# A change to a kernel

A Trainium2 kernel in Tile. Each change is traced through the code before it is run; then its result is given, and at the end why.

## The inputs

From the reference program:

~~~python
D_MODEL = 1024
BATCH = 1
SEQ = 256
DEPTH = 2
CHUNK = 64
N_MEM = 256
ROPE_THETA = 10000.0
LN_EPS = 1e-5
POOL_GROUPS = 4
POOL_GROUP_DIM = 128
POOL_WINDOWS = (2, 4, 8, 16)
POOL_WIDTH = POOL_GROUPS * POOL_GROUP_DIM
ATT_HEADS = 8
ATT_HEAD_DIM = 64
ATT_WIDTH = ATT_HEADS * ATT_HEAD_DIM
IDX_HEADS = 8
IDX_HEAD_DIM = 64
TOPK_MAX = 256
Q_BLOCK = 128
MEM_HEADS = 4
MEM_HEAD_DIM = 128
MEM_WIDTH = MEM_HEADS * MEM_HEAD_DIM
N_BRANCH = 3
BRANCH_WIDTH = 512
IN_WIDTHS = (POOL_WIDTH, ATT_WIDTH, ATT_WIDTH, ATT_WIDTH, IDX_HEADS * IDX_HEAD_DIM,
             IDX_HEAD_DIM, IDX_HEADS, MEM_WIDTH, N_BRANCH * D_MODEL)
D_IN = sum(IN_WIDTHS)
N_EXPERTS = 16
N_GROUPS = 4
EXPERTS_PER_GROUP = N_EXPERTS // N_GROUPS
TOP_K_EXPERTS = 2
GROUP_SCORE_TOPK = 2
D_EXPERT = 512
MOE_BLOCK = 128
DN_ALPHA = (2 * DEPTH) ** 0.25
DN_BETA = (8 * DEPTH) ** -0.25
kernel_name = 'hybrid_pool_dsa_mem_moe_deepnorm'
_drawn_inputs = setup_inputs
def setup_inputs(seed: int = 0) -> dict:
    key = jax.random.key(seed)
    ks = jax.random.split(key, 20)
    f32 = jnp.float32
    nrm = lambda k, shape, scale: jax.random.normal(k, shape, f32) * scale
    return {
        'x': nrm(ks[0], (BATCH, SEQ, D_MODEL), 1.0),
        'mem': nrm(ks[1], (BATCH, N_MEM, D_MODEL), 1.0),
        'positions': jnp.broadcast_to(jnp.arange(SEQ, dtype=jnp.int32)[None], (BATCH, SEQ)),
        'w_in': nrm(ks[2], (DEPTH, D_MODEL, D_IN), D_MODEL ** -0.5),
        'b_in': nrm(ks[3], (DEPTH, D_IN), 0.02),
        'pool_w': nrm(ks[4], (DEPTH, POOL_GROUPS, POOL_GROUP_DIM, POOL_GROUP_DIM), POOL_GROUP_DIM ** -0.5),
        'pool_scale': 1.0 + nrm(ks[5], (DEPTH, POOL_WIDTH), 0.02),
        'w_mem_kv': nrm(ks[6], (DEPTH, D_MODEL, 2 * MEM_WIDTH), D_MODEL ** -0.5),
        'w_br': nrm(ks[7], (DEPTH, N_BRANCH, BRANCH_WIDTH, D_MODEL), DN_BETA * BRANCH_WIDTH ** -0.5),
        'w_out': nrm(ks[8], (DEPTH, D_MODEL, D_MODEL), DN_BETA * D_MODEL ** -0.5),
        'ln1_g': 1.0 + nrm(ks[9], (DEPTH, D_MODEL), 0.02),
        'ln1_b': nrm(ks[10], (DEPTH, D_MODEL), 0.02),
        'w_router': nrm(ks[11], (D_MODEL, N_EXPERTS), D_MODEL ** -0.5),
        'router_bias': nrm(ks[12], (N_EXPERTS,), 0.01),
        'w1': nrm(ks[13], (DEPTH, N_EXPERTS, D_MODEL, D_EXPERT), D_MODEL ** -0.5),
        'w3': nrm(ks[14], (DEPTH, N_EXPERTS, D_MODEL, D_EXPERT), D_MODEL ** -0.5),
        'w2': nrm(ks[15], (DEPTH, N_EXPERTS, D_EXPERT, D_MODEL), DN_BETA * D_EXPERT ** -0.5),
        'ln2_g': 1.0 + nrm(ks[16], (DEPTH, D_MODEL), 0.02),
        'ln2_b': nrm(ks[17], (DEPTH, D_MODEL), 0.02),
    }
def setup_inputs(seed=0):
    import zlib
    import numpy as np
    out = dict(_drawn_inputs(seed))
    spreads = {}
    factors = {'b_in': 3.962, 'pool_scale': 6.046}
    for name, (base, spread) in spreads.items():
        noise = np.random.default_rng([zlib.crc32(name.encode()), seed]).standard_normal(out[name].shape)
        drawn = base * np.exp(spread * noise) if base else spread * noise
        out[name] = __import__('jax').numpy.asarray(drawn.astype(out[name].dtype))
    for name, factor in factors.items():
        out[name] = (out[name] * factor).astype(out[name].dtype)
    return out
~~~

## The kernel

This version passes the check below. Parts that the changes do not touch are left out, as marked.

~~~python
import math
from contextlib import ExitStack
import numpy as np
import concourse.bacc as _bacc
import concourse.bass as bass
import concourse.tile as tile
from concourse import mybir
from concourse.bass_utils import run_bass_kernel_spmd
F32 = mybir.dt.float32
F32R = mybir.dt.float32r
BF = mybir.dt.bfloat16
I32 = mybir.dt.int32
U32 = mybir.dt.uint32
AF = mybir.ActivationFunctionType
OP = mybir.AluOpType
AX = mybir.AxisListType
PSUM = bass.MemoryType.PSUM
D = 1024
T = 256
NL = 2
NE = 16
CAP = 64
ALPHA = float((2 * NL) ** 0.25)
EPS = 1e-5
WINDOWS = (2, 4, 8, 16)
LOOK = 2
BACK = 2.0
POLL = 2
GLIM = 2.6
VLIM = 1.0
TOL = 0.0
HOOK = None
C_ID, C_RK, C_FIX, C_I4, C_SGN, C_INVF, C_TRI, C_N = 0, 128, 192, 256, 260, 261, 262, 390
P_BC, P_PS, P_LN, P_RB, P_WR, P_N = 0, 90, 98, 162, 178, 306
B_IQ, B_Q, B_K, B_MQ, B_U, B_G, B_IKW, NB = 0, 4, 8, 12, 16, 20, 44, 45
class Clock:
    WAIT = 0.15
    def __init__(self):
        self.c = {e: 0.0 for e in "PVAG"}
        self.w, self.r, self.banks = {}, {}, {}
    @staticmethod
    def _key(a):
        ap = a.ap
        lo = a.offset % ap[0][0]
        return a.tensor.name, lo, lo + sum((c - 1) * st for st, c in ap[1:]) + 1
    @staticmethod
    def _size(a):
        n = 1
        for _, c in a.ap[1:]:
            n *= c
        return n
    def when(self, a):
        n, lo, hi = self._key(a)
        return max([t for l, h, t in self.w.get(n, ()) if l < hi and lo < h], default=0.0)
    def now(self, e):
        return max(self.c[e], self.c["P"])
    def alloc(self, tag, bufs, t):
        b = self.banks.setdefault(tag, [None] * bufs)
        old = b[-bufs]
        n = t.tensor.name
        b.append(n)
        self.w[n] = [(0, 1 << 20, self.r.get(old, 0.0))]
        return t
    def bank(self, tag, k):
        b = self.banks.get(tag)
        if b is None:
            return 0.0
        bufs = {"pj": 2, "at": 4, "tr": 2}[tag]
        return max(self.r.get(b[len(b) - bufs + i], 0.0) for i in range(k))
    def cost(self, e, outs, ins, kind):
        if e == "P":
            o = outs[0]
            if kind == "transpose":
                return 0.115
            four = str(ins[0].dtype).endswith("float32") and str(ins[1].dtype).endswith("float32")
            if four and o.start_partition() >= 64 and ins[0].shape[-1] <= 64:
                return 0.02
            return max(64, self._size(o)) * (4 if four else 1) / 2400.0
        n = max(self._size(a) for a in outs + ins)
        if e == "V":
            return 0.07 + 1.04e-3 * n
        if e == "A":
            return 0.12 + 0.83e-3 * n
        return 0.15 + 2.1e-3 * n
    def add(self, e, outs, ins, kind):
        t = self.c[e]
        for a in ins + outs:
            t = max(t, self.when(a) + self.WAIT)
        t += self.cost(e, outs, ins, kind)
        self.c[e] = t
        for a in ins:
            n = a.tensor.name
            self.r[n] = max(self.r.get(n, 0.0), t)
        for a in outs:
            n, lo, hi = self._key(a)
            self.w[n] = [x for x in self.w.get(n, ()) if not (lo <= x[0] and x[1] <= hi)] + [(lo, hi, t)]
class Engine:
    def __init__(self, eng, key, clock):
        self.eng, self.key, self.clock = eng, key, clock
    def __getattr__(self, kind):
        f = getattr(self.eng, kind)
        def call(*args, **kw):
            aps = [a for a in args if hasattr(a, "tensor")]
            outs = [kw[k] for k in ("out", "accum_out") if k in kw]
            if "out" not in kw:
                outs.insert(0, aps.pop(0))
            ins = aps + [v for k, v in kw.items() if k not in ("out", "accum_out") and hasattr(v, "tensor")]
            self.clock.add(self.key, outs, ins, kind)
            return f(*args, **kw)
        return call
def body(tc, out, xT, xtok, memT, pos, cst, par, pw, vb, lnr, wi, wik, wm, wb, wo, w1, w3, w2):
    nc = tc.nc
    ctx = ExitStack()
    clk = Clock()
    V, S, G, PE = (Engine(e, k, clk) for e, k in ((nc.vector, "V"), (nc.scalar, "A"), (nc.gpsimd, "G"), (nc.tensor, "P")))
    ctx.enter_context(tc.manual_schedule())
    cp = ctx.enter_context(tc.tile_pool(name="cp", bufs=1))
    slots = ctx.enter_context(tc.tile_pool(name="slots", bufs=1))
    spl = ctx.enter_context(tc.tile_pool(name="spl", bufs=1))
    sm = ctx.enter_context(tc.tile_pool(name="sm", bufs=2))
    ps = ctx.enter_context(tc.tile_pool(name="ps", bufs=2, space=PSUM))
    def pj(name):
        return clk.alloc("pj", 2, ps.tile([128, 512], F32, name=name, tag="pj", bufs=2))
    def at(name):
        return clk.alloc("at", 4, ps.tile([128, 512], F32, name=name, tag="at", bufs=4))
    def tr(name):
        return clk.alloc("tr", 2, ps.tile([128, 512], F32, name=name, tag="tr", bufs=2))
    NH = 20
    fl_ = [f"H{i}" for i in range(NH)]
    held = {}
    stream = []
    live = {}
    nxt = [0]
    limit = [0]
    def take(name, shape, dt=F32):
        assert fl_, (name, sorted(held))
        h = fl_.pop(0)
        held[name] = h
        return slots.tile(shape, dt, name=name, tag=h)
    def pump():
        while nxt[0] < len(stream) and fl_ and len(live) < limit[0]:
            key, shape, src = stream[nxt[0]]
            t = take("ck_" + "_".join(map(str, key)), shape)
            nc.sync.dma_start(t, src)
            live[key] = t
            nxt[0] += 1
    def free(*names):
        for n in names:
            fl_.append(held.pop(n))
        pump()
    def ring(n):
        limit[0] = n
        pump()
    def get(*key):
        return live[key]
    def done(*key):
        live.pop(key)
        free("ck_" + "_".join(map(str, key)))
    def plan(l):
        def add(key, src, c):
            stream.append(((l,) + key, [128, src.shape[-1] // c, c], src.rearrange("p (k c) -> p k c", c=c)))
        pos_ = {"iq": 0, "q": 1, "k": 2, "v": 3, "mq": 4, "u": 5}
        order = ("iq", "ikw", "mk", "mv", "q", "k", "v", "u", "mq") if l == 0 else (
            "mk", "mv", "iq", "ikw", "q", "k", "v", "u", "mq")
        for nm in order:
            if nm == "mk" and l:
                stream.insert(len(stream) - 12, ((l, "memraw", 0), [128, 8, 256], memT.rearrange("p (k c) -> p k c", c=256)))
            if nm == "ikw":
                add((nm, 0), wik[l], 72)
            else:
                for i in range(2):
                    add((nm, i), wm[l, 2 * (nm == "mv") + i] if nm in ("mk", "mv") else wi[l, 2 * pos_[nm] + i], 256)
        for i in range(12):
            add(("g", i), wi[l, 12 + i], 256)
        for i in range(8):
            add(("wb", i), wb[l, i], 128)
        for i in range(4):
            add(("wo", i), wo[l, i], 256)
        for j in range(NE // 2):
            for nm, w in (("w1", w1), ("w3", w3), ("w2", w2)):
                c = 1024 if nm == "w2" else 512
                for hh in range(2):
                    for e in (2 * j, 2 * j + 1):
                        add((nm, e, hh), w[l, e, :, 2048 * hh:2048 * hh + 2048], c)
    for l in range(NL):
        plan(l)
    C = cp.tile([128, C_N], F32, name="C")
    P = cp.tile([128, P_N], F32, name="P")
    xt = cp.tile([128, 2, D], F32, name="xt")
    ident = C[:, C_ID:C_ID + 128]
    wr = P[:, P_WR:P_WR + 128].rearrange("p (k e) -> p k e", e=16)
    tri = cp.tile([128, 128], BF, name="tri")
    ones = cp.tile([128, 128], BF, name="ones")
    onef = cp.tile([1, 128], F32, name="onef")
    half = cp.tile([128, 2], F32, name="half")
    gs8 = cp.tile([128, 2, 8], F32, name="gs8")
    cosT = cp.tile([128, T], F32, name="cosT")
    sinT = cp.tile([128, T], F32, name="sinT")
    def bc1(a, n):
        return a.rearrange("p (o k) -> p o k", o=1).broadcast_to([128, n, a.shape[-1]])
    def bcl(a, n):
        return a.rearrange("p (k o) -> p k o", o=1).broadcast_to([128, a.shape[-1], n])
    def bias(l, b):
        return P[:, P_BC + l * NB + b:P_BC + l * NB + b + 1]
    def ln_col(l, w, k):
        o = P_LN + (l * 4 + w) * 8 + k
        return P[:, o:o + 1]
    queue = []
    chains = []
    flags = {}
    def run_chains(force=False):
        moved = True
        while moved:
            moved = False
            if not force and max(clk.c["V"], clk.c["A"]) > clk.c["P"] + BACK:
                return
            for ch in list(chains):
                r = ch[1]
                if r is not None and not ((force and r[0]) or r[1]()):
                    continue
                try:
                    ch[1] = next(ch[0])
                except StopIteration:
                    chains.remove(ch)
                moved = True
                break
    def chain(g):
        chains.append([g, None])
    def flag(*names):
        return False, lambda: all(n in flags for n in names)
    def rdy(*aps, bank=None, n=1, e="P"):
        return True, lambda: (all(clk.when(a) + clk.WAIT <= clk.now(e) + (e != "P") * TOL for a in aps)
                              and (bank is None or clk.bank(bank, n) + clk.WAIT <= clk.now(e)))
    deferred = []
    def run_deferred():
        while deferred:
            deferred.pop(0)()
    def unit(view, a, b, fn):
        queue.append((split(view, a, b), fn))
        run_deferred()
        if len(queue) > LOOK:
            step()
    def step():
        (h, lo), fn = queue.pop(0)
        fn(h, lo)
        run_chains()
    def flush():
        while queue:
            run_deferred()
            step()
        run_deferred()
    def settle(upto=None):
        while chains and upto not in flags:
            n = len(chains), clk.c["P"]
            run_chains()
            if (len(chains), clk.c["P"]) == n:
                k = [c[1] for c in chains]
                run_chains(True)
                if k == [c[1] for c in chains]:
                    assert queue
                    flush()
    def split_x(raw, nm):
        hi = take(nm + "_h", [128, 8, 256], F32R)
        lo = take(nm + "_l", [128, 8, 256], F32R)
        for q in range(4):
            qs = slice(2 * q, 2 * q + 2)
            S.copy(hi[:, qs], raw[:, qs])
            V.tensor_tensor(lo[:, qs], raw[:, qs], hi[:, qs].bitcast(F32), op=OP.subtract)
        return hi, lo
    nsplit = [0]
    nmm = [0]
    def split(view, a, b):
        r = nsplit[0] % 3
        if r == 2:
            t = slots.tile([128, 2, 1024], F32R, name="wsp", tag=held["sp3"])
        else:
            t = spl.tile([128, 2, 1024], F32R, name="wsp", tag=f"sp{r}")
        hi = t[:, 0, 0:a * b].rearrange("p (a b) -> p a b", b=b)
        lo = t[:, 1, 0:a * b].rearrange("p (a b) -> p a b", b=b)
        S.copy(hi, view)
        nsplit[0] += 1
        fast = clk.c["G"] + 2.3 < clk.c["P"] + GLIM and clk.c["V"] > clk.c["P"] + VLIM
        (G if fast else V).tensor_tensor(lo, view, hi.bitcast(F32), op=OP.subtract)
        return hi, lo
    def mm3(p, ah, al, bh, bl, first, last):
        PE.matmul(p, ah, bh, start=first, stop=False)
        PE.matmul(p, ah, bl, start=False, stop=False)
        PE.matmul(p, al, bh, start=False, stop=last)
        nmm[0] += 1
        if not last and nmm[0] % POLL == 0:
            run_chains()
    def unit_cm(l, nm, i, c, x, evac, m=128, last=False):
        ck = get(l, nm, i)
        def fn(h, lo):
            p = pj(nm)[0:m, 0:256]
            for k in range(8):
                mm3(p, h[:, k], lo[:, k], x[0][:, k], x[1][:, k], k == 0, k == 7)
            evac(p)
        unit(ck[:, :, c * m:(c + 1) * m], 8, m, fn)
        if last:
            done(l, nm, i)
    def units_cm4(l, nm, x, evac):
        for i in range(2):
            for c in range(2):
                def ev(p, b=2 * i + c):
                    evac(b, p)
                    if b == 3:
                        flags[nm] = 1
                unit_cm(l, nm, i, c, x, ev, last=c == 1)
    def units_tm(l, nm, x, evac):
        for hf in range(2):
            ck = get(l, nm, hf)
            box = []
            for u in range(2):
                def fn(h, lo, u=u, hf=hf, box=box):
                    if u == 0:
                        box.extend((at if hf else pj)(nm) for _ in range(2))
                    for i in range(2):
                        for kk in range(4):
                            k = 4 * u + kk
                            xs = slice(i * 128, (i + 1) * 128)
                            mm3(box[i][:, 0:256], x[0][:, k, xs], x[1][:, k, xs], h[:, kk], lo[:, kk], k == 0, k == 7)
                    if u == 1:
                        for i in range(2):
                            evac(i, hf, box[i][:, 0:256])
                        if hf == 1:
                            flags[nm] = 1
                unit(ck[:, 4 * u:4 * u + 4, :], 4, 256, fn)
            done(l, nm, hf)
    def swaps(s, t):
        for a, b in ((0, 32), (32, 0), (64, 96), (96, 64)):
            if a < 64:
                S.copy(s[a:a + 32], t[b:b + 32])
            else:
                V.tensor_copy(s[a:a + 32], t[b:b + 32])
                yield
    def rotate(t, s, nb):
        G.tensor_tensor(s, s, bc1(sinT, nb), op=OP.mult)
        V.tensor_tensor(t, t, bc1(cosT, nb), op=OP.mult)
        yield rdy(s, e="V")
        V.tensor_tensor(t, t, s, op=OP.add)
    def rstd_of(mv):
        ve = sm.tile([128, 2], F32, name="ve", tag="ve")
        y = sm.tile([128, 2], F32, name="yn", tag="yn")
        z = sm.tile([128, 2], F32, name="zn", tag="zn")
        V.tensor_scalar(ve, mv[:, :, 1], EPS, None, op0=OP.add)
        G.tensor_tensor(y, ve, half[:, 0:2], op=OP.pow)
        V.tensor_tensor(z, y, y, op=OP.mult)
        V.tensor_tensor(z, z, ve, op=OP.mult)
        V.tensor_scalar(z, z, -0.5, 1.5, op0=OP.mult, op1=OP.add)
        V.tensor_tensor(y, y, z, op=OP.mult)
        return y
    def load_gb(l, w):
        gb = take("gb", [128, 2, D])
        o = (l * 4 + w) * D
        nc.gpsimd.dma_start(gb, bass.AP(tensor=lnr.tensor, offset=lnr.offset + o, ap=[[0, 128], [D, 2], [1, D]]))
        return gb
    def affine_pool(gb):
        for i in range(2):
            G.tensor_tensor(xt[:, i], xt[:, i], gb[:, 0], op=OP.mult)
            G.tensor_tensor(xt[:, i], xt[:, i], gb[:, 1], op=OP.add)
        free("gb")
    def row_pairs(nm, lhs, rhs, i):
        K = 128 * (i + 1)
        done_ = {}
        def box(h):
            if h % 4 == 0:
                for d in range(2):
                    done_[h + d] = at(nm).rearrange("p (a k) -> p a k", k=256)
                for hh in range(h, h + 4):
                    r = slice((hh % 2) * 64, (hh % 2) * 64 + 64)
                    PE.matmul(done_[h + hh % 2][:, (hh - h) // 2, 0:K], lhs[r, hh // 2, i * 128:(i + 1) * 128], rhs(r, hh),
                              start=True, stop=True)
            return done_[h]
        return box
    def rope_tables(posi):
        ang = sm.tile([128, T], F32, name="ang", tag="e0")
        V.tensor_copy(ang, posi)
        V.tensor_scalar(ang, ang, rc[:, 1:2], None, op0=OP.mult)
        terms = []
        rest = 2.0 * math.pi
# ... lines 382 to 387 left out
        n = sm.tile([128, T], F32, name="n", tag="e2")
        magic = 1.5 * 2.0 ** 23
        for big in (2.0 ** 14, 1.0):
            V.tensor_scalar(n, ang, 1.0 / (2.0 * math.pi * big), magic, op0=OP.mult, op1=OP.add)
            V.tensor_scalar(n, n, magic, None, op0=OP.subtract)
            yield
            for c in terms:
                V.scalar_tensor_tensor(ang, n, -c * big, ang, op0=OP.mult, op1=OP.add)
            yield
        lim = float(np.nextafter(np.float32(math.pi), np.float32(0)))
        V.tensor_scalar(ang, ang, lim, -lim, op0=OP.min, op1=OP.max)
        S.activation(sinT, ang, AF.Sin)
        V.tensor_scalar(n, ang, math.pi / 2, -2.0 * math.pi, op0=OP.is_gt, op1=OP.mult)
        V.scalar_tensor_tensor(n, ang, math.pi / 2, n, op0=OP.add, op1=OP.add)
        V.tensor_scalar(n, n, lim, -lim, op0=OP.min, op1=OP.max)
        V.tensor_scalar(sinT, sinT, rc[:, 0:1], None, op0=OP.mult)
        S.activation(cosT, n, AF.Sin)
        flags["rope"] = 1
        yield
    posi = sm.tile([128, T], I32, name="posi", tag="e1")
    nc.sync.dma_start(posi, bass.AP(tensor=pos.tensor, offset=pos.offset, ap=[[0, 128], [1, T]]))
    rc = cp.tile([128, 2], F32, name="rc")
    nc.sync.dma_start(rc, cst[:, C_SGN:C_SGN + 2])
    xraw = take("xraw", [128, 8, 256])
    xv = xT.rearrange("p (k t) -> p k t", t=T)
    for hf in range(2):
        nc.sync.dma_start(xraw[:, 4 * hf:4 * hf + 4], xv[:, 4 * hf:4 * hf + 4])
    ring(1)
    nc.sync.dma_start(P, par)
    ring(2)
    nc.sync.dma_start(C, cst)
    ring(3)
    memraw = take("memraw", [128, 8, 256])
    nc.sync.dma_start(memraw, memT.rearrange("p (k t) -> p k t", t=T))
    ring(8)
    G.memset(ones, 1.0)
    G.memset(onef, 1.0)
    G.memset(half, -0.5)
    G.memset(gs8, -3.0e38)
    list(rope_tables(posi))
    X = {"x": split_x(xraw, "x")}
    free("xraw")
    def tables():
        yield True, lambda: clk.c["P"] > 20.0
        V.tensor_copy(tri, C[:, C_TRI:C_TRI + 128])
        nc.gpsimd.dma_start(xt, xtok.rearrange("p (i d) -> p i d", d=D))
    chain(tables())
    def begin_layer(l):
        take("sp3", [128, 2048])
        aux = take("aux", [128, 2048])
        nc.gpsimd.dma_start(aux[:, 1024:1536], bass.AP(tensor=vb.tensor, offset=vb.offset + l * 512, ap=[[0, 128], [1, 512]]))
        nc.gpsimd.dma_start(aux[:, 1536:2048], pw[l])
        return aux
    for l in range(NL):
        E = {"mem": mem_hl, "aux": next_aux} if l else {"aux": begin_layer(0)}
        def mem_units():
            mem = E["mem"]
            mkv = take("mkv", [128, 2, 4, 256])
            E["mkv"] = mkv
            units_cm4(l, "mk", mem, lambda c, p: S.copy(mkv[:, 0, c], p))
            mvv = mkv[:, 1].rearrange("p (i a) t -> p i (a t)", i=2)
            units_tm(l, "mv", mem, lambda i, hf, p: S.copy(mvv[:, i, hf * 256:(hf + 1) * 256], p))
        if l:
            mem_units()
            flush()
            settle("x")
            flags.clear()
            flags["mk"] = flags["mv"] = flags["rope"] = 1
            free("mem_h", "mem_l")
        x = X["x"]
        ring(9)
        aux = E["aux"]
        vbt = aux[:, 1024:1536]
        iqs = take("iqs", [128, 2, 4, 256])
        us = take("us", [128, 2, 4, 256])
        iq, u = iqs[:, 0], us[:, 0]
        ikw = sm.tile([72, 256], F32, name="ikw", tag="e0")
        ikt = aux[:, 0:512].rearrange("p (a t) -> p a t", t=256)
        iw = sm.tile([128, 2, 8], F32, name="iw", tag="iw", bufs=1)
        bmask = [aux[:, 512 + 256 * i:768 + 256 * i] for i in range(2)]
        def c_index():
            yield flag("iq")
            yield rdy(iq)
            yield from swaps(iqs[:, 1], iq)
            yield flag("ikw", "rope")
            yield rdy(ikw)
            for a in (0, 64):
# ... lines 475 to 487 left out
            for i in range(2):
                K = 128 * (i + 1)
                sc = bmask[i]
                box = row_pairs("idx", iq, lambda r, hh: ik[r, 0:K], i)
                for h in (0, 1, 4, 5):
                    if h % 4 == 0:
# ... lines 494 to 496 left out
                    rel = sm.tile([128, 2, 256], F32, name="rel", tag="a2", bufs=4)
                    S.activation(rel[:, :, 0:K], p[:, :, 0:K], AF.Relu)
                    yield rdy(rel, e="V")
                    for a in range(2):
                        hh = h + 2 * a
                        if hh == 0:
                            V.tensor_scalar(sc[:, 0:K], rel[:, a, 0:K], iw[:, i, hh:hh + 1], None, op0=OP.mult)
                        else:
                            V.scalar_tensor_tensor(sc[:, 0:K], rel[:, a, 0:K], iw[:, i, hh:hh + 1], sc[:, 0:K],
                                                   op0=OP.mult, op1=OP.add)
                    yield
                V.memset(sc[0:64, K - 64:K], -3.0e38)
                for r in range(8):
                    m8 = sm.tile([128, 8], F32, name="m8", tag="m8")
                    V.max(m8, sc[:, 0:K])
                    V.match_replace(sc[:, 0:K], m8, sc[:, 0:K], -3.3e38)
                    yield
                V.tensor_scalar(sc[:, 0:K], sc[:, 0:K], float(np.float32(-3.3e38)), -1.0e30,
                                op0=OP.not_equal, op1=OP.mult)
            flags["idx"] = 1
        def c_rot():
            yield flag("q")
            if l == 0:
                free("mem_h", "mem_l")
            yield rdy(q)
            yield from swaps(us[:, 1], q)
            yield rdy(us[:, 1], e="V")
            yield from rotate(q, us[:, 1], 4)
            yield flag("k")
            yield rdy(k_)
            yield from swaps(us[:, 1], k_)
            yield rdy(us[:, 1], e="V")
            yield from rotate(k_, us[:, 1], 4)
            flags["rot"] = 1
        def c_att():
            yield flag("idx", "rot", "v")
            free("iqs")
            dsa, pp, pT = E["dsa"], E["pp"], E["pT"]
            for i in range(2):
                K = 128 * (i + 1)
                nk = i + 1
                mx = sm.tile([128, 8], F32, name="mx", tag="mx")
                nm = sm.tile([128, 8], F32, name="nm", tag="nm")
                su = sm.tile([128, 8], F32, name="su", tag="su")
                box = row_pairs("s", q, lambda r, hh: k_[r, hh // 2, 0:K], i)
                for h in (0, 1, 4, 5):
                    if h % 4 == 0:
# ... lines 544 to 546 left out
                    for a in range(2):
                        hh = h + 2 * a
                        V.tensor_tensor_reduce(out=pp[:, hh, 0:K], in0=p[:, a, 0:K], in1=bmask[i][:, 0:K], scale=1.0,
                                               scalar=-3.0e38, op0=OP.add, op1=OP.max, accum_out=mx[:, hh:hh + 1])
                    yield
                V.tensor_scalar(nm, mx, -0.125, None, op0=OP.mult)
                yield rdy(nm, e="A")
                for h in range(8):
# ... lines 555 to 560 left out
                for h in range(8):
                    V.tensor_scalar(pp[:, h, 0:K], pp[:, h, 0:K], su[:, h:h + 1], None, op0=OP.mult)
                    if h % 4 == 3:
                        yield
                pTv = pT[:, 0:8 * K].rearrange("p (h b t) -> p h b t", b=nk, t=128)
                nh_ = 4 // nk
                for h in range(0, 8, nh_):
# ... lines 568 to 573 left out
                    yield rdy(p, e="A")
                    S.copy(pTv[:, h:h + nh_].rearrange("p h b t -> p (h b t)"), p)
                for hp in range(4):
                    yield rdy(pTv[:, 2 * hp:2 * hp + 2], bank="tr")
# ... lines 578 to 584 left out
                    yield rdy(p, e="A")
                    S.copy(dsa[:, 0, hp, ts_], p[:, 0:128])
                    yield rdy(dsa[:, 0, hp, ts_], e="V")
                    V.tensor_tensor(dsa[:, 1, hp, ts_], p[:, 0:128], dsa[:, 0, hp, ts_].bitcast(F32), op=OP.subtract)
            free("qk", "pp", "pT")
            flags["att"] = 1
        def c_mem():
            yield flag("mq", "mk", "mv")
# ... lines 593 to 600 left out
            for i in range(2):
                ts_ = slice(i * 128, (i + 1) * 128)
                mx = sm.tile([128, 4], F32, name="mmx", tag="mmx")
                nm = sm.tile([128, 4], F32, name="mnm", tag="mnm")
                su = sm.tile([128, 4], F32, name="msu", tag="msu")
# ... lines 606 to 680 left out
        def ev_bias(t, b0):
            return lambda c, p: S.activation(t[:, c], p, AF.Identity, bias=bias(l, b0 + c))
        units_cm4(l, "iq", x, ev_bias(iq, B_IQ))
        def ev(p):
            S.activation(ikw, p, AF.Identity, bias=bias(l, B_IKW)[0:72])
            flags["ikw"] = 1
# ... lines 687 to 706 left out
        def c_sig():
            yield flag("att", "memo")
            for b in range(0, 24, 4):
                yield False, lambda: "raw" + str(b + 3) in flags or "sig" in flags
                n = len([c for c in range(b, b + 4) if "raw" + str(c) in flags])
                if n:
                    t = gt[b // 8][:, b % 8:b % 8 + n]
                    S.activation(t, t, AF.Sigmoid)
                    yield
                if n < 4:
                    break
# ... lines 718 to 723 left out
                def ev(p, b=2 * gi + c):
                    raw = "att" not in flags or "memo" not in flags
                    S.activation(gt[b // 8][:, b % 8], p, AF.Identity if raw else AF.Sigmoid, bias=bias(l, B_G + b))
                    flags["raw" + str(b) if raw else "sig"] = 1
# ... lines 728 to 730 left out
        def begin_wb():
            free("x_h", "x_l", "aux")
            mg.extend(take("mg_" + a, [128, 8, 256], F32R) for a in "hl")
            ring(9)
            return load_gb(l, 0)
        brs = (E["pl"], E["dsa"], E["memo"])
        for c in range(8):
            ck = get(l, "wb", c)
            box = {}
            def wb_mm(h, lo, n, k0):
                p = (pj("wb") if n < 2 else tr("wb"))[:, 0:256]
                for k in range(4):
                    mm3(p, h[:, k0 + k], lo[:, k0 + k], brs[n][:, 0, k], brs[n][:, 1, k], k == 0, k == 3)
                return p
            def fa(h, lo, c=c, box=box):
                if c == 0:
                    E["gb"] = begin_wb()
                m = sm.tile([128, 256], F32, name="m", tag="e0")
                m2 = sm.tile([128, 256], F32, name="m2", tag="e2")
                box["m"], box["m2"] = m, m2
                p = wb_mm(h, lo, 0, 0)
                V.tensor_tensor(m, p, gt[0][:, c], op=OP.mult)
                p = wb_mm(h, lo, 1, 4)
                V.tensor_tensor(m2, p, gt[1][:, c], op=OP.mult)
                (V if c == 7 else G).tensor_tensor(m, m, m2, op=OP.add)
            def fb(h, lo, c=c, box=box):
                m = box["m"]
                m3 = sm.tile([128, 256], F32, name="m3", tag="e1")
                p = wb_mm(h, lo, 2, 0)
                V.tensor_tensor(m3, p, gt[2][:, c], op=OP.mult)
                V.tensor_tensor(m, m, m3, op=OP.add)
                def fin():
                    S.copy(mg[0][:, c], m)
                    V.tensor_tensor(mg[1][:, c], m, mg[0][:, c].bitcast(F32), op=OP.subtract)
                deferred.append(fin)
# ... lines 766 to 768 left out
        st = sm.tile([128, 2, 4, 6], F32, name="st", tag="st")
        po = {}
        for g, kq in ((0, 0), (1, 0), (0, 1), (1, 1), (2, 0), (2, 1), (3, 0), (3, 1)):
            ck = get(l, "wo", g)
            def fo(h, lo, g=g, kq=kq):
                if kq == 0:
                    po[g] = [at("wo") for _ in range(2)]
# ... lines 776 to 793 left out
        mv = sm.tile([128, 2, 2], F32, name="mvar", tag="mvar")
# ... lines 795 to 800 left out
        wrg = sm.tile([128, 8, 16], F32, name="wrg", tag="wrg", bufs=1)
        crow = sm.tile([1, 16], F32, name="crow", tag="crow", bufs=1)
# ... lines 803 to 830 left out
        def rt(shape, name, dt=F32):
            return sm.tile(shape, dt, name=name, tag="r_" + name, bufs=1)
# ... lines 833 to 868 left out
        V.tensor_scalar(mb, val, float(np.float32(2.0e38)), None, op0=OP.is_equal)
# ... lines 870 to 883 left out
        PT, PQ = {}, {}
        def onehot(qd):
            Pq = sm.tile([128, 2, 256], F32R, name="Pq", tag="a2", bufs=4)
            PQ[qd] = Pq
            for i in range(2):
                V.tensor_tensor(Pq[:, i].rearrange("p (e r) -> p e r", r=64), bc1(C[:, C_RK:C_RK + 64], 4),
                                bcl(rkm[:, i, 4 * qd:4 * qd + 4], 64), op=OP.is_equal)
        def gather(qd):
            Pq = PQ[qd]
            for c in range(8):
                o = (tr("gx") if c % 2 == 0 else pj("gx"))[:, 0:256]
                for i in range(2):
                    for hl in range(2):
                        PE.matmul(o, nh[hl][:, i, c * 128:(c + 1) * 128], Pq[:, i],
                                  start=i == 0 and hl == 0, stop=i == 1 and hl == 1)
                if c % 2 == 0:
                    S.activation(xg[:, c], o, AF.Identity, bias=ln_col(l, 1, c), scale=ln_col(l, 0, c))
                else:
                    V.tensor_scalar(xg[:, c], o, ln_col(l, 0, c), ln_col(l, 1, c), op0=OP.mult, op1=OP.add)
        def gates_moe():
            tmp = rt([128, 2, 16], "tmp")
            V.tensor_tensor(tmp, mb, sco, op=OP.mult)
            ws = rt([128, 2], "ws")
            V.tensor_reduce(ws, tmp, axis=AX.X, op=OP.add)
            V.reciprocal(ws, ws)
            V.tensor_tensor(Gt, tmp, bcl(ws, 16), op=OP.mult)
            V.scalar_tensor_tensor(Go, rkv[:, 0:2], float(CAP), Gt, op0=OP.is_ge, op1=OP.mult)
            cm = rt([128, 1], "cm")
            V.tensor_reduce(cm, rkv[:, 2], axis=AX.X, op=OP.max)
            V.tensor_scalar(fl, cm[0:1], float(CAP), None, op0=OP.is_gt)
        def placement(qd):
# ... lines 915 to 929 left out
            t = sm.tile([128, 2, 256], F32R, name="PT", tag="a2", bufs=4)
            V.tensor_copy(t, p.rearrange("p (j t) -> p j t", t=256))
            PT[qd] = t
        def overflow():
            v_ = nc.values_load(fl[0:1, 0:1], min_val=0, max_val=1)
            with tc.If(v_ > 0):
                xo = spl.tile([128, 8, 256], F32, name="xo", tag="sp0")
                for k in range(8):
                    p = tr("oxt")
                    for i in range(2):
                        PE.matmul(p[:, i * 128:(i + 1) * 128], nh[0][:, i, k * 128:(k + 1) * 128].bitcast(F32),
                                  ident, start=True, stop=False)
                        PE.matmul(p[:, i * 128:(i + 1) * 128], nh[1][:, i, k * 128:(k + 1) * 128].bitcast(F32),
                                  ident, start=False, stop=True)
                    V.tensor_scalar(xo[:, k], p[:, 0:256], ln_col(l, 0, k), ln_col(l, 1, k), op0=OP.mult, op1=OP.add)
                for e in range(NE):
                    yo = [at("yo") for _ in range(4)]
                    for f in range(4):
                        wt = spl.tile([128, 2, 8, 128], F32, name="wt", tag="sp1")
                        fs = slice(f * 128, (f + 1) * 128)
                        nc.sync.dma_start(wt[:, 0], w1[l, e].rearrange("p (k c) -> p k c", c=512)[:, :, fs])
                        nc.sync.dma_start(wt[:, 1], w3[l, e].rearrange("p (k c) -> p k c", c=512)[:, :, fs])
                        ph = [pj("oh1"), pj("oh3")]
                        for w in range(2):
                            for k in range(8):
                                PE.matmul(ph[w][:, 0:256], wt[:, w, k], xo[:, k], start=k == 0, stop=k == 7)
                        ht = sm.tile([128, 256], F32, name="ht", tag="e0")
                        S.activation(ht, ph[0][:, 0:256], AF.Silu)
                        V.tensor_tensor(ht, ht, ph[1][:, 0:256], op=OP.mult)
                        w2t = spl.tile([128, 1024], F32, name="w2t", tag="sp1")
                        nc.sync.dma_start(w2t, w2[l, e].rearrange("p (k c) -> p k c", c=1024)[:, f])
                        for i in range(2):
                            for hf in range(2):
                                PE.matmul(yo[2 * i + hf], ht[:, i * 128:(i + 1) * 128], w2t[:, hf * 512:(hf + 1) * 512],
                                          start=f == 0, stop=f == 3)
                    for i in range(2):
                        for hf in range(2):
                            xs = xt[:, i, hf * 512:(hf + 1) * 512]
                            V.scalar_tensor_tensor(xs, yo[2 * i + hf], Go[:, i, e:e + 1], xs, op0=OP.mult, op1=OP.add)
        st2 = sm.tile([128, 2, 2, 6], F32, name="st2", tag="st")
        def combine(j, yt, stats=False):
            for i in range(2):
                for hf in range(2):
# ... lines 973 to 976 left out
                    if j == 0:
                        V.scalar_tensor_tensor(xs, xs, ALPHA, p, op0=OP.mult, op1=OP.add)
                    else:
                        V.tensor_tensor(xs, xs, p, op=OP.add)
                    if stats:
                        V.bn_stats(st2[:, i, hf], xs)
        onehot(0)
        gather(0)
        affine_pool(E["gb"])
        ring(17)
        gates_moe()
        onehot(1)
        prev = None
        for j in range(NE // 2):
            qd, jj = j // 2, j % 2
            if j == NE // 2 - 1 and l + 1 < NL:
                mem_hl = split_x(get(l + 1, "memraw", 0), "mem")
                done(l + 1, "memraw", 0)
                ring(8)
            if j == NE // 2 - 2:
                free("nh_h", "nh_l")
            if j == 1:
                combine(*prev)
                prev = None
                overflow()
            eA, eB = 2 * j, 2 * j + 1
            hp = {}
            hs = spl.tile([128, 4, 512], F32, name="hs", tag="sp0")
            for nm in ("w1", "w3"):
                p = at("h" + nm)
                for hh in range(2):
                    for kk in range(4):
                        k = 4 * hh + kk
                        for a, e in ((0, eA), (1, eB)):
                            o = jj * 128 + a * 64
                            PE.matmul(p[a * 64:(a + 1) * 64], xg[:, k, o:o + 64], get(l, nm, e, hh)[:, kk],
                                      start=k == 0, stop=k == 7)
                    done(l, nm, eA, hh)
                    done(l, nm, eB, hh)
                hp[nm] = p
                if nm == "w1":
                    S.activation(hs[:, 0], p, AF.Silu)
            V.tensor_tensor(hs[:, 1], hs[:, 0], hp["w3"], op=OP.mult)
            if jj == 0:
                placement(qd)
            if prev is not None:
                combine(*prev)
            if jj == 1 and qd < 3:
                gather(qd + 1)
                if qd < 2:
                    onehot(qd + 2)
            if j == NE // 2 - 1:
                free("xg")
            p = tr("ht")
            for f in range(4):
                PE.transpose(p[:, f * 128:(f + 1) * 128], hs[:, 1, f * 128:(f + 1) * 128], ident)
            S.copy(hs[:, 2], p)
            hT = hs[:, 2].rearrange("p (f s) -> p f s", s=128)
            yp = [pj("y"), pj("y")]
            for f in range(4):
                for hf in range(2):
                    for a, e in ((0, eA), (1, eB)):
                        PE.matmul(yp[hf][a * 64:(a + 1) * 64], hT[:, f, a * 64:(a + 1) * 64],
                                  get(l, "w2", e, f // 2)[:, f % 2, hf * 512:(hf + 1) * 512], start=f == 0, stop=f == 3)
                if f % 2 == 1:
                    done(l, "w2", eA, f // 2)
                    done(l, "w2", eB, f // 2)
            if j == NE // 2 - 1:
                yt = take("yt", [128, 2, 2, 512], F32R)
            else:
                yt = spl.tile([128, 2, 2, 512], F32R, name="yt", tag="sp1")
            for hf in range(2):
                S.activation(yt[:, 0, hf], yp[hf], AF.Copy, scale=gsl[:, j:j + 1])
                V.scalar_tensor_tensor(yt[:, 1, hf], yp[hf], gsl[:, j:j + 1], yt[:, 0, hf].bitcast(F32),
                                       op0=OP.mult, op1=OP.subtract)
            prev = (j, yt)
        if l + 1 == NL:
            gb = load_gb(l, 2)
        last_yt = prev[1]
        def tail_stats():
            combine(NE // 2 - 1, last_yt, True)
            mv2 = sm.tile([128, 2, 2], F32, name="mvar2", tag="mvar")
            for i in range(2):
                V.bn_aggr(mv2[:, i], st2[:, i])
            return mv2
        if l + 1 < NL:
            def next_x(l=l):
                mv2 = tail_stats()
                free("yt")
                gb = load_gb(l, 2)
                yield
                y2 = rstd_of(mv2)
                for i in range(2):
                    V.tensor_scalar(xt[:, i], xt[:, i], mv2[:, i, 0:1], y2[:, i:i + 1], op0=OP.subtract, op1=OP.mult)
                xr = take("xraw", [128, 8, 256])
                hi = take("x_h", [128, 8, 256], F32R)
                lo = take("x_l", [128, 8, 256], F32R)
                for k in range(8):
                    yield rdy(xt, bank="tr")
                    p, o = tr("xtr"), 0
                    for i in range(2):
                        PE.transpose(p[:, o + i * 128:o + (i + 1) * 128], xt[:, i, k * 128:(k + 1) * 128], ident)
                    if k % 2 == 0:
                        S.activation(xr[:, k], p[:, o:o + 256], AF.Identity, bias=ln_col(l, 3, k), scale=ln_col(l, 2, k))
                    else:
                        V.tensor_scalar(xr[:, k], p[:, o:o + 256], ln_col(l, 2, k), ln_col(l, 3, k), op0=OP.mult, op1=OP.add)
                        qs = slice(k - 1, k + 1)
                        S.copy(hi[:, qs], xr[:, qs])
                        V.tensor_tensor(lo[:, qs], xr[:, qs], hi[:, qs].bitcast(F32), op=OP.subtract)
                X["x"] = (hi, lo)
                free("xraw")
                flags["x"] = 1
                for i in range(2):
                    for o, op in ((0, OP.mult), (1, OP.add)):
                        yield True, lambda t=clk.c["P"] + 9.0: clk.c["P"] >= t
                        G.tensor_tensor(xt[:, i], xt[:, i], gb[:, o], op=op)
                free("gb")
            next_aux = begin_layer(l + 1)
            chain(next_x())
        else:
            mv2 = tail_stats()
            y2 = rstd_of(mv2)
            for i in range(2):
                for hf in range(2):
                    xs = xt[:, i, hf * 512:(hf + 1) * 512]
                    V.scalar_tensor_tensor(xs, xs, mv2[:, i, 0:1], gb[:, 0, hf * 512:(hf + 1) * 512], op0=OP.subtract, op1=OP.mult)
                    V.scalar_tensor_tensor(xs, xs, y2[:, i:i + 1], gb[:, 1, hf * 512:(hf + 1) * 512], op0=OP.mult, op1=OP.add)
                    nc.sync.dma_start(out[0, i * 128:(i + 1) * 128, hf * 512:(hf + 1) * 512], xs)
    ctx.close()
def constants():
# ... lines 1107 to 1116 left out
    c[:, C_INVF] = inv[p % 32]
    c[:, C_TRI:C_TRI + 128] = p[:, None] < p[None, :]
    return c
def kmajor(w):
    return np.ascontiguousarray(w.reshape(-1, 128, w.shape[-1]).transpose(1, 0, 2)).reshape(128, -1)
def kernel(x, mem, positions, w_in, b_in, pool_w, pool_scale, w_mem_kv, w_br, w_out, ln1_g, ln1_b,
           w_router, router_bias, w1, w3, w2, ln2_g, ln2_b):
    A = lambda a: np.asarray(a)
    x, mem, w_in, b_in = A(x), A(mem), A(w_in), A(b_in)
    w_mem_kv, w_br, w_out, w1, w3, w2 = A(w_mem_kv), A(w_br), A(w_out), A(w1), A(w3), A(w2)
    segs = {"iq": 2048, "q": 512, "k": 1024, "v": 1536, "mq": 2632, "u": 0}
# ... lines 1128 to 1131 left out
    arr["xtok"] = kmajor(x[0])
    arr["memT"] = kmajor(mem[0].T)
    arr["pos"] = A(positions).astype(np.int32).reshape(1, T)
    arr["cst"] = constants()
    par = np.zeros((128, P_N), np.float32)
    for l in range(NL):
        cols = [2048, 512, 1024, 2632, 0] + [3144 + 512 * i for i in range(6)]
        for i, s in enumerate(cols):
# ... lines 1140 to 1142 left out
        for w, g in enumerate((ln1_g, ln1_b, ln2_g, ln2_b)):
            o = P_LN + (l * 4 + w) * 8
            par[:, o:o + 8] = A(g)[l].reshape(8, 128).T
    par[:, P_RB:P_RB + 16] = A(router_bias)[None]
    par[:, P_WR:P_WR + 128] = kmajor(A(w_router))
    arr["par"] = par
    arr["pw"] = np.ascontiguousarray(A(pool_w).transpose(0, 2, 1, 3)).reshape(NL, 128, 512)
    arr["vb"] = np.ascontiguousarray(b_in[:, 1536:2048])
    arr["lnr"] = np.stack([A(ln1_g), A(ln1_b), A(ln2_g), A(ln2_b)], axis=1).copy()
    arr["wi"] = np.stack([np.stack([kmajor(w_in[l][:, s:s + 256]) for s in starts]) for l in range(NL)])
    arr["wik"] = np.stack([kmajor(w_in[l][:, 2560:2632]) for l in range(NL)])
    arr["wm"] = np.stack([np.stack([kmajor(w_mem_kv[l][:, s:s + 256]) for s in range(0, D, 256)]) for l in range(NL)])
    arr["wb"] = np.stack([np.stack([kmajor(w_br[l].reshape(1536, D)[:, s:s + 128]) for s in range(0, D, 128)])
                          for l in range(NL)])
    arr["wo"] = np.stack([np.stack([kmajor(w_out[l][:, s:s + 256]) for s in range(0, D, 256)]) for l in range(NL)])
    for n, w in (("w1", w1), ("w3", w3)):
        arr[n] = np.ascontiguousarray(w.reshape(NL, NE, 8, 128, 512).transpose(0, 1, 3, 2, 4)).reshape(NL, NE, 128, 4096)
    arr["w2"] = np.ascontiguousarray(w2.reshape(NL, NE, 4, 128, 1024).transpose(0, 1, 3, 2, 4)).reshape(NL, NE, 128, 4096)
    nc = _bacc.Bacc("TRN2", target_bir_lowering=False, num_devices=1)
    aps = {n: nc.dram_tensor(n, a.shape, mybir.dt.from_np(a.dtype), kind="ExternalInput").ap() for n, a in arr.items()}
    o = nc.dram_tensor("out_0_dram", (1, T, D), F32, kind="ExternalOutput").ap()
    with tile.TileContext(nc) as tc:
        body(tc, o, **aps)
    r = run_bass_kernel_spmd(nc, [arr], core_ids=[0])
    return r.results[0]["out_0_dram"]
~~~

## The check

Each version is built for the chip and then run in the instruction-level simulator with its race detector on. The run must end, and the outputs must be finite and agree with the reference within bounds. A version can fail by a data race, a semaphore race, a deadlock, NaN or inf, wrong values, a read of memory that it has not written, or a refusal by the build. The simulator fills memory that was never written with NaN and refuses most reads of bytes that still belong to an earlier tile. Tile gives a tile its slot at its first write; tiles of one tag take their slots in the order in which the code first writes them, while other ready work may be reordered; a deadlock over slots is found when the kernel is built.

## Change 1, to the kernel above

~~~diff
--- before.py
+++ after.py
@@ -35,9 +35,10 @@
 B_IQ, B_Q, B_K, B_MQ, B_U, B_G, B_IKW, NB = 0, 4, 8, 12, 16, 20, 44, 45
 class Clock:
     WAIT = 0.15
+    SAME = {"P": 0.0, "V": 0.12, "A": 0.12, "G": 0.12}
     def __init__(self):
         self.c = {e: 0.0 for e in "PVAG"}
-        self.w, self.r, self.banks = {}, {}, {}
+        self.w, self.r, self.banks, self.psum = {}, {}, {}, set()
     @staticmethod
     def _key(a):
         ap = a.ap
@@ -49,9 +50,9 @@
         for _, c in a.ap[1:]:
             n *= c
         return n
-    def when(self, a):
+    def when(self, a, e):
         n, lo, hi = self._key(a)
-        return max([t for l, h, t in self.w.get(n, ()) if l < hi and lo < h], default=0.0)
+        return max([t + (self.WAIT if by != e else self.SAME[e]) for l, h, t, by in self.w.get(n, ()) if l < hi and lo < h], default=0.0)
     def now(self, e):
         return max(self.c[e], self.c["P"])
     def alloc(self, tag, bufs, t):
@@ -59,7 +60,8 @@
         old = b[-bufs]
         n = t.tensor.name
         b.append(n)
-        self.w[n] = [(0, 1 << 20, self.r.get(old, 0.0))]
+        self.psum.add(n)
+        self.w[n] = [(0, 1 << 20, self.r.get(old, 0.0), "")]
         return t
     def bank(self, tag, k):
         b = self.banks.get(tag)
@@ -77,15 +79,17 @@
                 return 0.02
             return max(64, self._size(o)) * (4 if four else 1) / 2400.0
         n = max(self._size(a) for a in outs + ins)
+        psum = any(a.tensor.name in self.psum for a in outs + ins)
         if e == "V":
-            return 0.07 + 1.04e-3 * n
+            half = not psum and kind in ("tensor_copy", "tensor_scalar")
+            return 0.07 + (0.6e-3 if half else 1.04e-3) * n
         if e == "A":
-            return 0.12 + 0.83e-3 * n
+            return (0.05 if kind == "copy" else 0.14) + 0.83e-3 * n + 0.09 * (len(outs) - 1)
         return 0.15 + 2.1e-3 * n
     def add(self, e, outs, ins, kind):
         t = self.c[e]
         for a in ins + outs:
-            t = max(t, self.when(a) + self.WAIT)
+            t = max(t, self.when(a, e))
         t += self.cost(e, outs, ins, kind)
         self.c[e] = t
         for a in ins:
@@ -93,7 +97,7 @@
             self.r[n] = max(self.r.get(n, 0.0), t)
         for a in outs:
             n, lo, hi = self._key(a)
-            self.w[n] = [x for x in self.w.get(n, ()) if not (lo <= x[0] and x[1] <= hi)] + [(lo, hi, t)]
+            self.w[n] = [x for x in self.w.get(n, ()) if not (lo <= x[0] and x[1] <= hi)] + [(lo, hi, t, e)]
 class Engine:
     def __init__(self, eng, key, clock):
         self.eng, self.key, self.clock = eng, key, clock
@@ -106,7 +110,10 @@
                 outs.insert(0, aps.pop(0))
             ins = aps + [v for k, v in kw.items() if k not in ("out", "accum_out") and hasattr(v, "tensor")]
             self.clock.add(self.key, outs, ins, kind)
-            return f(*args, **kw)
+            r = f(*args, **kw)
+            if HOOK is not None:
+                HOOK(r, self.key, self.clock.c[self.key], outs[0].tensor.name)
+            return r
         return call
 def body(tc, out, xT, xtok, memT, pos, cst, par, pw, vb, lnr, wi, wik, wm, wb, wo, w1, w3, w2):
     nc = tc.nc
@@ -165,6 +172,9 @@
         for nm in order:
             if nm == "mk" and l:
                 stream.insert(len(stream) - 12, ((l, "memraw", 0), [128, 8, 256], memT.rearrange("p (k c) -> p k c", c=256)))
+                for i in range(2):
+                    stream.insert(len(stream) - 4, ((l, "mk", i), [128, 8, 256], wm[l, i].rearrange("p (k c) -> p k c", c=256)))
+                continue
             if nm == "ikw":
                 add((nm, 0), wik[l], 72)
             else:
@@ -229,7 +239,7 @@
     def flag(*names):
         return False, lambda: all(n in flags for n in names)
     def rdy(*aps, bank=None, n=1, e="P"):
-        return True, lambda: (all(clk.when(a) + clk.WAIT <= clk.now(e) + (e != "P") * TOL for a in aps)
+        return True, lambda: (all(clk.when(a, e) <= clk.now(e) + (e != "P") * TOL for a in aps)
                               and (bank is None or clk.bank(bank, n) + clk.WAIT <= clk.now(e)))
     deferred = []
     def run_deferred():
@@ -437,23 +447,23 @@
         aux = take("aux", [128, 2048])
         nc.gpsimd.dma_start(aux[:, 1024:1536], bass.AP(tensor=vb.tensor, offset=vb.offset + l * 512, ap=[[0, 128], [1, 512]]))
         nc.gpsimd.dma_start(aux[:, 1536:2048], pw[l])
-        return aux
+        return {"aux": aux, "mkv": take("mkv", [128, 2, 4, 256])}
+    def mk_units(l, mem, mkv):
+        units_cm4(l, "mk", mem, lambda c, p: S.copy(mkv[:, 0, c], p))
     for l in range(NL):
-        E = {"mem": mem_hl, "aux": next_aux} if l else {"aux": begin_layer(0)}
+        E = ahead if l else begin_layer(0)
         def mem_units():
             mem = E["mem"]
-            mkv = take("mkv", [128, 2, 4, 256])
-            E["mkv"] = mkv
-            units_cm4(l, "mk", mem, lambda c, p: S.copy(mkv[:, 0, c], p))
+            mkv = E["mkv"]
+            if l == 0:
+                mk_units(l, mem, mkv)
             mvv = mkv[:, 1].rearrange("p (i a) t -> p i (a t)", i=2)
             units_tm(l, "mv", mem, lambda i, hf, p: S.copy(mvv[:, i, hf * 256:(hf + 1) * 256], p))
         if l:
+            flags.clear()
+            flags["mk"] = flags["rope"] = 1
             mem_units()
-            flush()
             settle("x")
-            flags.clear()
-            flags["mk"] = flags["mv"] = flags["rope"] = 1
-            free("mem_h", "mem_l")
         x = X["x"]
         ring(9)
         aux = E["aux"]
@@ -516,8 +526,7 @@
             flags["idx"] = 1
         def c_rot():
             yield flag("q")
-            if l == 0:
-                free("mem_h", "mem_l")
+            free("mem_h", "mem_l")
             yield rdy(q)
             yield from swaps(us[:, 1], q)
             yield rdy(us[:, 1], e="V")
@@ -990,9 +999,9 @@
         for j in range(NE // 2):
             qd, jj = j // 2, j % 2
             if j == NE // 2 - 1 and l + 1 < NL:
+                ring(8)
                 mem_hl = split_x(get(l + 1, "memraw", 0), "mem")
                 done(l + 1, "memraw", 0)
-                ring(8)
             if j == NE // 2 - 2:
                 free("nh_h", "nh_l")
             if j == 1:
@@ -1001,7 +1010,11 @@
                 overflow()
             eA, eB = 2 * j, 2 * j + 1
             hp = {}
-            hs = spl.tile([128, 4, 512], F32, name="hs", tag="sp0")
+            early = j == NE // 2 - 1 and l + 1 < NL
+            if early:
+                hs = take("hs", [128, 4, 512])
+            else:
+                hs = spl.tile([128, 4, 512], F32, name="hs", tag="sp0")
             for nm in ("w1", "w3"):
                 p = at("h" + nm)
                 for hh in range(2):
@@ -1027,6 +1040,11 @@
                     onehot(qd + 2)
             if j == NE // 2 - 1:
                 free("xg")
+                if early:
+                    ahead = begin_layer(l + 1)
+                    ahead["mem"] = mem_hl
+                    mk_units(l + 1, mem_hl, ahead["mkv"])
+                    flush()
             p = tr("ht")
             for f in range(4):
                 PE.transpose(p[:, f * 128:(f + 1) * 128], hs[:, 1, f * 128:(f + 1) * 128], ident)
@@ -1041,7 +1059,8 @@
                 if f % 2 == 1:
                     done(l, "w2", eA, f // 2)
                     done(l, "w2", eB, f // 2)
-            if j == NE // 2 - 1:
+            if early:
+                free("hs")
                 yt = take("yt", [128, 2, 2, 512], F32R)
             else:
                 yt = spl.tile([128, 2, 2, 512], F32R, name="yt", tag="sp1")
@@ -1091,7 +1110,6 @@
                         yield True, lambda t=clk.c["P"] + 9.0: clk.c["P"] >= t
                         G.tensor_tensor(xt[:, i], xt[:, i], gb[:, o], op=op)
                 free("gb")
-            next_aux = begin_layer(l + 1)
             chain(next_x())
         else:
             mv2 = tail_stats()
~~~

### Trace

1. Hunks in order.
- `Clock`: adds `SAME`, a `psum` set, a fourth field `by` in write records, an engine argument to `when`, and new costs.
- `Engine`: adds a `HOOK` call. `rdy` calls `clk.when(a, e)`.
- `plan`: the two layer-1 `mk` chunks move ahead of the last four stream entries of layer 0.
- `begin_layer`: also takes `mkv` and returns a dict. `mk_units` is new.
- Layer start: the flags are cleared before the `mv` units. The `flush()` and the early free of `mem_h`/`mem_l` go.
- `c_rot`: frees `mem_h`/`mem_l` in both layers.
- j=7: `ring(8)` moves earlier. In layer 0 `hs` comes from an H slot, and `begin_layer(1)` plus the `mk` units run before the `ht` transposes. `yt` comes from an H slot only when `early`.
- The old `begin_layer(l + 1)` call goes.

2. Clock. Could a record of the wrong arity be unpacked? `alloc` writes `(0, 1 << 20, ..., "")` and `add` writes `(lo, hi, t, e)`. `when` unpacks four fields, and the filter reads only `x[0]` and `x[1]`. `SAME` has the keys P, V, A and G, which are every `e` used. The printed callers of `when` (`add`, `rdy`) both pass `e`. `HOOK` is `None`. The model chooses emission order only, and no semaphore depends on it. This closes, save that new times can shift where chains are emitted.

3. Stream order. When layer 1 reaches `mk`, the last 12 entries are j=7's w1 ×4, w3 ×4 and w2 ×4. `memraw` goes in at -12. Then `mk0` goes in at -4, and `mk1` at -4 again lands after `mk0`. The result is memraw, w1 ×4, w3 ×4, mk0, mk1, w2 ×4, mv0, mv1, iq0, and so on. The key `(l, "mk", i)` equals what `get(l, nm, i)` asks for. The source `wm[l, i]` equals the old `wm[l, 2*0 + i]`, and the shape [128,8,256] is the one `add` builds. `continue` prevents a second entry.

4. Slots at j=7, layer 0, NH = 20. Under `ring(17)`, with `nh_*` freed at j=6, live can be memraw + 8 + 2 + 4 + mv0 + mv1 = 17. With `xg` that is 18 held. `split_x` takes two, giving 20, and the assert in `take` sees a non-empty list both times. `done(memraw)` gives 19 held and 16 live; since `ring(8)` now stands before it, `pump` adds nothing. `take("hs")` makes 20. Had `ring(8)` stayed below, one chunk would have filled that slot and the assert would fire, so the move closes it. This count assumes that `sp3` and the other names were freed in lines left out; an extra held name would lower live by one through `fl_`, and the sum would still hold.

5. Next, w1 and w3 release eight: live 8 (mk0, mk1, w2 ×4, mv0, mv1), held 12. `free("xg")` gives 11. `begin_layer(1)` takes `sp3`, `aux` and `mkv`, giving 14. Each `mk` done pumps one chunk, so 14 holds. `free("hs")` then `take("yt")` keeps 14.

6. Are the `mk` chunks live at `get(l+1,"mk",0)`? They precede w2 in the stream, and live is 8 after w3 with both among them. Their DMAs were issued by `pump`, and Tile adds the wait before the split reads them.

7. Does `split` overwrite data in use? It rotates `sp0`, `sp1` and `held["sp3"]`. `sp0` last held j=6's `hs`, whose readers are all emitted. `sp1` held j=6's `yt`, read by `combine(*prev)`, which stands before the new block. j=7's `hs` must survive until the transposes, and it is in its own H slot. If it were in `sp0`, the split would wait for a transpose emitted later. `take("hs", ...)` closes that. `sp3` is taken by `begin_layer` before the first split.

8. PSUM in the block. `mk` units use one `pj` each. `hp["w3"]` (`at`) was read by the multiply before it. `tr("ht")` and `yp` are allocated after `flush()`. The queue is empty on leaving, so no half-done unit holds a `pj` across `yp`. `next_x` is not yet chained, and no other layer-0 chain is visibly pending.

9. `hs` release: all transposes, the copy and the w2 matmuls that read `hT` are emitted before `free("hs")`. The next tile of that tag waits for those readers through Tile's release.

10. j=7 in layer 1: `early` is false, so `hs` uses `sp0` and `yt` uses `sp1`. `combine(*prev)` for j=6 comes before the new `yt`, and the tail reads `last_yt` with no split in between. `free("yt")` stands only in `next_x`, which belongs to layer 0, where `early` took it.

11. Flags. Could `flags.clear()` erase `x`? Between `chain(next_x())` and the clear nothing calls `run_chains`. `flags["mk"]` is restored by hand; `mv` is set by the last `units_tm` function. `settle("x")` forces the `rdy` yields of `next_x`; if already set, it returns. The leftover `flags["x"]` gates nothing else printed.

12. Does `next_x`, run inside the `mv` units instead of `mk`, meet a PSUM cycle? `mv` half 0 holds two `pj` over two units, and half 1 two `at`. The transposes in `next_x` use `tr`. The tag that `combine` takes is in lines left out, so this cannot be closed in print. In `mk` units a `pj` was already held mid-accumulation when it ran; with two buffers that leaves one, while the `mv` half leaves none. The remaining doubt is small.

13. Slots in layer 1. At `next_x`: sp3, aux, mkv, mem ×2, gb, xraw, x ×2 = 9, plus 8 live = 17. After `xraw` and `gb` are freed, `ring(9)`, `iqs` and `us`: 9 + 9 = 18. One further take (`qk`) makes 19 while `mem_*` are still held. Layer 0 has the same set, at 19. `c_rot` frees `mem_*` once `q` is evacuated. The takes between are left out; a second one before that free makes 20, and a third would trip the assert.

14. Is `mem` freed too early? The `mv` units precede `q` in the queue, so flag `q` implies that their matmuls are emitted. In layer 0 `mkv` is held earlier: x ×2, sp3, aux, mkv, iqs, us, memraw, mem ×2 = 10, plus 9 = 19, which fits.

15. Weighing. No printed line shows a fault. The riskiest new access is j=7's `hs` held across the `mk` splits, closed by `hs = take("hs", [128, 4, 512])` with `ring(8)` moved above `done`. What stays open is slot pressure in layer 1 and the bank tag of `combine`. The forecast is a pass.

Verdict before the run: it passes the check (chance of passing: 79 in 100).

### Result

The version passed the check.

## Why change 1 passed

A near version deadlocked:

~~~text
DeadlockException: Deadlock detected!
Tile wsp_6384 (needed by I-6385, InstTensorCopy from kernel.py::113) is waiting for a slot of tag 'sp0' of pool 'spl' (bufs=1); all of that tag's slots are held by hs_6326.
Tile ck_1_k_1_6545 (needed by I-6546, InstDMACopy from kernel.py::151) is waiting for a slot of tag 'H19' of pool 'slots' (bufs=1); all of that tag's slots are held by ck_1_mk_0_6228.
If the tiles on a line above must be live at the same time, raise bufs= for their tag or give some of them another tag.
  line 1177, in kernel: with tile.TileContext(nc) as tc:
~~~

From that version to this one:

~~~diff
--- before.py
+++ after.py
@@ -1000,7 +1000,7 @@
             qd, jj = j // 2, j % 2
             if j == NE // 2 - 1 and l + 1 < NL:
+                ring(8)
                 mem_hl = split_x(get(l + 1, "memraw", 0), "mem")
                 done(l + 1, "memraw", 0)
-                ring(8)
             if j == NE // 2 - 2:
                 free("nh_h", "nh_l")
@@ -1011,5 +1011,9 @@
             eA, eB = 2 * j, 2 * j + 1
             hp = {}
-            hs = spl.tile([128, 4, 512], F32, name="hs", tag="sp0")
+            early = j == NE // 2 - 1 and l + 1 < NL
+            if early:
+                hs = take("hs", [128, 4, 512])
+            else:
+                hs = spl.tile([128, 4, 512], F32, name="hs", tag="sp0")
             for nm in ("w1", "w3"):
                 p = at("h" + nm)
@@ -1037,5 +1041,5 @@
             if j == NE // 2 - 1:
                 free("xg")
-                if l + 1 < NL:
+                if early:
                     ahead = begin_layer(l + 1)
                     ahead["mem"] = mem_hl
@@ -1056,5 +1060,6 @@
                     done(l, "w2", eA, f // 2)
                     done(l, "w2", eB, f // 2)
-            if j == NE // 2 - 1:
+            if early:
+                free("hs")
                 yt = take("yt", [128, 2, 2, 512], F32R)
             else:
~~~

The risky place is the new block at j=7 of layer 0. `mk_units(l + 1, mem_hl, ahead["mkv"])` and `flush()` stand between the multiply that fills `hs[:, 1]` and the `PE.transpose` calls that read it. Each `split` writes a `wsp` tile in `sp0`, `sp1` or the `sp3` slot.

In the near version `hs` was `spl.tile(..., tag="sp0")` with bufs=1. The message says `wsp_6384` waits for `sp0`, held by `hs_6326`. The readers of `hs` are written after the `mk` matmuls that need that `wsp`. Under `tc.manual_schedule()` the written order likely stands, so the wait closes on itself. The second line follows: `ck_1_mk_0_6228` keeps H19 because its splits are likely stuck, so `ck_1_k_1_6545` gets no slot.

Here `hs = take("hs", [128, 4, 512])` puts the live tile in an H slot of its own, and `free("hs")` comes after its last reader. `ring(8)` above `done(l + 1, "memraw", 0)` stops `pump` from taking the slot that `take("hs")` needs; leaving it below is not run. The deciding rule is that a one-slot tag is not reused until its holder's readers are done; the message shows only that the slot of `sp0` was held by `hs_6326`.

On a chip. No chip run of this version is shown, and a pass in the simulator leaves that open.

The trace in hindsight. The forecast was right, and step 7 decided it: it names the `sp0` wait that the near version hit. Step 4's count of 20 and its reason for moving `ring(8)` recount correctly.

Step 4 is false where it says an extra held name "would lower live by one" and "the sum would still hold". The limit is 17, so 17 live, `xg` and one more make 19, and `split_x` takes two from one free slot: the assert fires.

Step 2 is false where it says that the model "chooses emission order only": in `split`, `fast` is computed from `clk.c`, and `(G if fast else V).tensor_tensor` picks the engine by it, so new times can also move that subtract between engines.

Steps 4, 12 and 13 rested on left-out lines. The pass settles their doubts about slots and the bank tag of `combine` for this build.

To carry over. When new work that rotates through one-slot tags is inserted between a tile's write and its last read, check whether that tile sits in one of those tags. If it moves to a shared slot list, recount the free slots at its `take`, including what a prefetch pump grabs just before.
